# A change to a kernel

A Trainium2 kernel in raw Bass. Each change is traced through the code before it is run; then its result is given, and at the end why.

## The inputs

From the reference program:

~~~python
D_MODEL = 1024
BATCH = 1
SEQ = 1024
DEPTH = 1
DEC_BATCH = 1
DEC_SEQ = 64
PAST_LEN = 1024
CHUNK = 64
QUERY_BLOCK = 128
MIX_WIDTH = D_MODEL
RET_HEADS = 4
RET_HEAD_DIM = MIX_WIDTH // 2 // RET_HEADS
RET_WIDTH = RET_HEADS * RET_HEAD_DIM
RET_ROPE_THETA = 10000.0
ATT_HEADS = 8
ATT_HEAD_DIM = (MIX_WIDTH - RET_WIDTH) // ATT_HEADS
ATT_WIDTH = ATT_HEADS * ATT_HEAD_DIM
ATT_KV_HEADS = 2
ATT_ROT_DIM = ATT_HEAD_DIM // 4
ATT_ROPE_THETA = 500000.0
IDX_HEADS = 8
IDX_DIM = 64
IDX_ROT_DIM = IDX_DIM // 4
MAX_TOPK = 256
NORM_EPS = 1e-6
SPLIT_SIZES = (RET_WIDTH, RET_WIDTH, RET_WIDTH, RET_WIDTH,
               ATT_WIDTH, ATT_KV_HEADS * ATT_HEAD_DIM, ATT_KV_HEADS * ATT_HEAD_DIM, ATT_WIDTH,
               IDX_HEADS * IDX_DIM, IDX_DIM, IDX_HEADS)
D_IN = sum(SPLIT_SIZES)
SPLIT_POINTS = tuple(sum(SPLIT_SIZES[:i + 1]) for i in range(len(SPLIT_SIZES) - 1))
kernel_name = "hybrid_retention_dsa_stream_step"
_drawn_inputs = setup_inputs
def setup_inputs(seed: int = 0) -> dict:
    key = jax.random.key(seed)
    ks = jax.random.split(key, 11)
    f32 = jnp.float32
    return {
        'x_prompt': jax.random.normal(ks[0], (BATCH, SEQ, D_MODEL), f32),
        'x_sample': jax.random.normal(ks[1], (DEC_BATCH, DEC_SEQ, D_MODEL), f32),
        'state_ret': 0.05 * jax.random.normal(ks[2], (DEPTH, DEC_BATCH, RET_HEADS, RET_HEAD_DIM, RET_HEAD_DIM), f32),
        'cache_k': jax.random.normal(ks[3], (DEPTH, DEC_BATCH, PAST_LEN, ATT_KV_HEADS, ATT_HEAD_DIM), f32),
        'cache_v': jax.random.normal(ks[4], (DEPTH, DEC_BATCH, PAST_LEN, ATT_KV_HEADS, ATT_HEAD_DIM), f32),
        'cache_kidx': jax.random.normal(ks[5], (DEPTH, DEC_BATCH, PAST_LEN, IDX_DIM), f32),
        'norm_g': 1.0 + 0.05 * jax.random.normal(ks[6], (DEPTH, D_MODEL), f32),
        'w_in': jax.random.normal(ks[7], (DEPTH, D_MODEL, D_IN), f32) * (D_MODEL ** -0.5),
        'ret_gn_g': 1.0 + 0.05 * jax.random.normal(ks[8], (DEPTH, RET_WIDTH), f32),
        'w_out': jax.random.normal(ks[9], (DEPTH, MIX_WIDTH, D_MODEL), f32) * (MIX_WIDTH ** -0.5),
        'final_g': 1.0 + 0.05 * jax.random.normal(ks[10], (D_MODEL,), f32),
    }
def setup_inputs(seed=0):
    import zlib
    import numpy as np
    out = dict(_drawn_inputs(seed))
    spreads = {}
    factors = {'ret_gn_g': 3.006, 'cache_k': 2.672}
    for name, (base, spread) in spreads.items():
        noise = np.random.default_rng([zlib.crc32(name.encode()), seed]).standard_normal(out[name].shape)
        drawn = base * np.exp(spread * noise) if base else spread * noise
        out[name] = __import__('jax').numpy.asarray(drawn.astype(out[name].dtype))
    for name, factor in factors.items():
        out[name] = (out[name] * factor).astype(out[name].dtype)
    return out
~~~

## The kernel

This version passes the check below. Parts that the changes do not touch are left out, as marked.

~~~python
from contextlib import ExitStack
from math import erf, sqrt
import numpy as np
import concourse.bass as bass
from concourse import mybir
F32 = mybir.dt.float32
F32R = mybir.dt.float32r
BF16 = mybir.dt.bfloat16
ALU = mybir.AluOpType
ACT = mybir.ActivationFunctionType
AX_X = mybir.AxisListType.X
P = 128
D = 1024
KD = D // P
SEQ, DEC, PAST = 1024, 64, 1024
CHUNK = 64
NT = SEQ // P
TILES = NT + 1
SAMPLE = NT
RH, RD = 4, 128
AH, HD, KVH = 8, 64, 2
IH = 8
# ... lines 23 to 26 left out
BW = 512
# ... lines 28 to 50 left out
def attention_order(t):
    scores = lambda h: [("score", h, c) for c in range(len(chunks_of(t)))]
    groups = range(len(groups_of(t)))
    order, last, exps = scores(0) + scores(1) + [("exp", 0, 0)], None, 1
# ... lines 55 to 58 left out
    for h in range(heads):
        for g in groups:
# ... lines 61 to 63 left out
            last = (h, g)
# ... lines 65 to 79 left out
PRODUCTS = 3 * KD
# ... lines 81 to 107 left out
def constants():
# ... lines 109 to 122 left out
    decay = np.stack([np.where(seen, np.exp(g * np.abs(n - m)), 0.0) for g in lg], 1)
    first = (m < DEC) & (n < 2 * DEC)
    decay_s = np.stack([np.where(first, np.exp(g * np.abs(n % DEC - m)), 0.0) for g in lg], 1)
    from_start = np.stack([np.broadcast_to(np.exp(g * (np.arange(P) + 1)), (P, P)) for g in lg], 1)
# ... lines 127 to 149 left out
def hybrid_stream_step(nc, x_prompt, x_sample, state_ret, cache_k, cache_v, cache_kidx, norm_g, w_in,
# ... lines 151 to 153 left out
    xp, xs = x_prompt[0], x_sample[0]
    w_rows = w_in[0].rearrange("(k p) n -> p k n", p=P)
    wo_rows = w_out[0].rearrange("(k p) n -> p k n", p=P)
    gn_row = ret_gn_g
    fg_row = final_g.rearrange("(a d) -> a d", a=1)
# ... lines 159 to 165 left out
    att_mem = nc.dram_tensor("attended", (TILES * P, BW), F32).ap()
    ret_mem = nc.dram_tensor("retained", (TILES * P, BW), F32).ap()
    xT_mem = nc.dram_tensor("turned_x", (TILES * P, 2, D), F32).ap()
    with ExitStack() as ctx:
        place = [(nc.sbuf_base + 63) // 32 * 32]
        def sb(name, shape, dt=F32, at=None):
            size = int(np.prod(shape[1:])) * (2 if dt == BF16 else 4)
            where = place if at is None else at
            t = nc.alloc_sbuf_tensor_at(name, shape, dt, offset=where[0])
            where[0] += (size + 31) // 32 * 32
            return t
        SLOTS = 4
# ... lines 178 to 181 left out
        at = [where_slots + (SLOTS - 1) * w_bytes]
        early = [sb(f"early{g}", [P, EARLY, BW], at=at) for g in range(2)]
        at = [where_slots + (2 * SLOTS - 1) * w_bytes]
        early += [sb(f"early{g}", [P, EARLY, BW], at=at) for g in range(2, 4)]
        STAGES = 3
# ... lines 187 to 193 left out
        stats = sb("stats", [P, 2, 6])
# ... lines 195 to 197 left out
        rstd = sb("rstd", [P, 4])
        x_sq = sb("x_sq", [P, 2])
        x_rstd = sb("x_rstd", [P, 1])
        xin = sb("xin", [P, D])
        xT = sb("xT", [P, 2, KD, P], F32R)
        xT_hi, xT_lo = xT[:, 0], xT[:, 1]
# ... lines 204 to 231 left out
        ao = probs[0][:, 0:BW]
        assert place[0] <= nc.sbuf_usable_end, place[0]
        at = [phase_start]
        rq_row, rk_row, rv_row = (sb(f"{x}_row", [P, RH, RD], at=at) for x in ("rq", "rk", "rv"))
        rtmp = sb("rtmp", [P, RH, RD], at=at)
        kd_row = sb("kd_row", [P, RH, RD], at=at)
# ... lines 238 to 253 stand in the diff
        drained = [ctx.enter_context(nc.semaphore(f"drained{b}")) for b in range(NB)]
        def sem(name):
            return ctx.enter_context(nc.semaphore(name))
        const_in = sem("const_in")
        x_in = sem("x_in")
        stage_in = [sem(f"stage_in{i}") for i in range(STAGES)]
# ... lines 260 to 265 left out
        stat_done = sem("stat_done")
        ms_ready = sem("ms_ready")
        rstd_ready = sem("rstd_ready")
        xn_ready = sem("xn_ready")
# ... lines 270 to 275 stand in the diff
        q_roped = sem("q_roped")
        kv_roped = sem("kv_roped")
        kv_stored = sem("kv_stored")
# ... lines 279 to 286 left out
        ones_ready = sem("ones_ready")
        value_done = sem("value_done")
        topk_step = sem("topk_step")
# ... lines 290 to 295 stand in the diff
        kd_ready = sem("kd_ready")
        rqd_ready = sem("rqd_ready")
        squared = sem("squared")
        ro_stored = sem("ro_stored")
        state_zero = sem("state_zero")
        state_stored = sem("state_stored")
        mix_in = sem("mix_in")
        y_in = sem("y_in")
        mixed_ready = sem("mixed_ready")
        y_ready = sem("y_ready")
        y_stored = sem("y_stored")
        fg_in = sem("fg_in")
        uses = [0] * NB
        use = {}
        turn = [0]
        def take(key, b=None):
            if b is None:
# ... lines 313 to 368 left out
        def of(key):
            return bank[bank_use(key)[0]]
# ... lines 371 to 373 left out
        def wait_drained(eng, key):
            b, n = bank_use(key)
            eng.wait_ge(drained[b], n + 1)
# ... lines 377 to 382 left out
        def drains(key):
            return drained[bank_use(key)[0]], 1
# ... lines 385 to 413 left out
        def wait_value(eng, no):
            if no >= 0:
                if isinstance(value_no[no], int):
                    eng.wait_ge(value_done, value_no[no])
                else:
                    wait_filled(eng, value_no[no])
# ... lines 420 to 437 left out
            return 2 * t + 2
        def stat_no(what, t):
            return 1 + t if what == "y" else t
# ... lines 441 to 448 stand in the diff
        items = (slot_items(0, "iq") + slot_items(1, "kv") + slot_items(2, "aq") + slot_items(3, "rq")
                 + [(None, "ci", 0)]
                 + slot_items(0, "rk") + slot_items(2, "rv") + slot_items(1, "rg")
                 + slot_items(3, "ag") + slot_items(0, "wo0") + slot_items(2, "wo1"))
        COLS = {"iq": [(C_IQ, 0, BW)], "kv": [(C_IK, 0, HD), (C_AK, HD, 2 * KVH * HD), (C_IW, HD + 2 * KVH * HD, IH)],
                "aq": [(C_AQ, 0, BW)], "rq": [(C_RQ, 0, BW)], "rk": [(C_RK, 0, BW)], "rv": [(C_RV, 0, BW)],
                "rg": [(C_RG, 0, BW)], "ag": [(C_AG, 0, BW)], "wo0": [(0, 0, BW)], "wo1": [(BW, 0, BW)]}
        item_no = {(w, k): i for i, (_, w, k) in enumerate(items)}
# ... lines 457 to 474 left out
        SLOT = {w: slot for slot, w, _ in items}
        WIDTH = {w: sum(c[2] for c in COLS[w]) for w in COLS}
# ... lines 477 to 484 left out
        def _(sp):
            def load(i):
                slot, w, k = items[i]
                buf, (done, _) = raw(i), staged[i]
                if i >= N_EARLY + STAGES:
                    slot2, w2, k2 = items[i - STAGES]
                    if slot2 is None:
                        wait_filled(sp, ("turn_ci", 0))
                    else:
                        sp.wait_ge(w_split, split_no[w2, k2])
                if w == "ci":
                    sp.dma_start(buf[:].rearrange("p (b d) -> p b d", d=HD), ic).then_inc(done, 16)
                else:
                    rows = wo_rows if w.startswith("wo") else w_rows
                    for src, dst, n in COLS[w]:
                        sp.dma_start(buf[:, dst:dst + n], rows[:, k, src:src + n]).then_inc(done, 16)
            def load_early(w):
                for k in range(0, KD, EARLY):
                    i = item_no[w, k]
                    if i >= 4 * EARLY:
                        _, w2, k2 = items[i - 3 * EARLY - 1]
                        sp.wait_ge(w_split, split_no[w2, k2])
# ... lines 507 to 509 left out
            def load_x(t):
                if t:
                    wait_filled(sp, ("x1", "A", t - 1))
                for half in range(2):
                    src = xs if t == SAMPLE else xp[t * P + half * DEC:t * P + (half + 1) * DEC, :]
                    sp.dma_start(xin[half * DEC:(half + 1) * DEC, :], src).then_inc(x_in, 16)
            def store_turned(t):
                wait_drained(sp, ("x1", "A", t))
                sp.dma_start(xT_mem[t * P:(t + 1) * P, :, :], xT_raw)\
                  .then_inc(xT_stored, 16)
            def load_turned(phase, t):
                for half in range(2):
                    if isinstance(t, int) and (phase, t) == ("R", 0):
                        if half == 0:
                            wait_filled(sp, ("aq", "A", SAMPLE))
# ... lines 525 to 543 stand in the diff
            sp.dma_start(ident[:], identity).then_inc(const_in, 16)
            sp.dma_start(fold_t[:], fold).then_inc(const_in, 16)
            sp.dma_start(rope_t[:], rope_att.rearrange("p (t n) -> p t n", n=2 * ROT)).then_inc(const_in, 16)
            load_early("iq")
# ... lines 548 to 553 left out
            for t in range(2, TILES):
                load_x(t)
                for i in {4: (27, 28), 5: (29, 30), 6: (31,), 7: (32,)}.get(t, ()):
                    load(i)
                store_turned(t - 1)
            store_turned(SAMPLE)
            for i in range(item_no["rk", 0], item_no["rk", STAGES]):
                load(i)
# ... lines 562 to 590 stand in the diff
                pe.wait_ge(xn_ready, t + 1)
                for half in range(2):
                    key = (f"x{half}", "A", t)
                    wait_free(pe, key)
                    for j in range(4):
                        k = 4 * half + j
                        mm = pe.transpose(of(key)[:, j * P:(j + 1) * P], xin[:, k * P:(k + 1) * P], ident[:])
                    mm.then_inc(*fills(key))
            def product(key, slot, width, hi, lo, w=None, part=(0, PRODUCTS), x=None, last=False):
                if part[0] == 0:
                    wait_free(pe, key)
                out = of(key)[:, 0:width]
# ... lines 603 to 609 stand in the diff
                    if w and which == 0:
                        pe.wait_ge(w_split, split_no[w, k])
                    mm = pe.matmul(out, (lo if which == 2 else hi)[:, k, :],
                                   (w_lo if which == 1 else w_hi)[slot][:, k, 0:width],
                                   start=(i == 0), stop=(i == PRODUCTS - 1))
                    if last and i == PRODUCTS // 2 - 1:
# ... lines 616 to 623 stand in the diff
                    mm = pe.transpose(of(key)[:, j * P:(j + 1) * P], rows[:, j * P:(j + 1) * P], ident[:])
                mm.then_inc(*fills(key))
            def turn_heads(key, row, heads):
                wait_free(pe, key)
                for j, h in enumerate(heads):
                    mm = pe.transpose(of(key)[:, j * P:(j + 1) * P], row[:, h].rearrange("p a d -> p (a d)"), ident[:])
# ... lines 630 to 679 left out
            def attend(t):
# ... lines 681 to 684 left out
                for kind, h, n in attention_order(t):
# ... lines 686 to 704 left out
                    else:
# ... lines 706 to 710 left out
                        for j, (blk, rows) in enumerate(groups_of(t)[n]):
                            last = blk == len([1 for g in groups_of(t) for _ in g]) - 1
# ... lines 713 to 741 left out
            def retain(t, st, ahead, first=False):
# ... lines 743 to 764 left out
                if isinstance(t, int) and t == SAMPLE:
                    pe.wait_ge(r_const_in, R_CONSTS)
# ... lines 767 to 779 left out
            def project_r(name, t, first=False):
                project(name, f"r{name}", "R", t, first, x=("spill", spill_no("R", t)) if name == "q" else None,
                        last=(name == "v"))
            def retain_tile(t, first=False):
                retain(t, state, (lambda: project_r("q", t + 1), lambda: project_r("k", t + 1),
                                  lambda: project_r("v", t + 1)), first)
            for name in "qkv":
                project_r(name, 0, True)
            retain_tile(0, True)
# ... lines 789 to 797 stand in the diff
                    pe.wait_ge(mixed_ready, 2 * t + half + 1)
                    turn_rows((f"turn{half}", "O", t), mixed[:, half * BW:(half + 1) * BW], 4)
            def out_tile(t, first=False, gates=True, t_last=False):
# ... lines 801 to 815 left out
        def _(act):
            def round_w(w, k):
                i = item_no[w, k]
                act.wait_ge(*staged[i])
                if w == "rq":
                    act.wait_ge(w_split, N_EARLY)
                if w in slot_free:
                    wait_filled(act, slot_free[w])
                g = ones8 if w.startswith("wo") else g_in
                act.activation(w_hi[SLOT[w]][:, k, 0:WIDTH[w]], raw(i)[:, 0:WIDTH[w]],
                               ACT.Identity, scale=g[:, k:k + 1]).then_inc(w_rounded, 1)
            def hi(key, dst, src=None):
                wait_filled(act, key)
                act.copy(dst, of(key)[:] if src is None else src).then_inc(hi_ready, 1)
# ... lines 830 to 832 left out
            def square_x(t):
                act.wait_ge(x_in, 32 * (t + 1))
                act.activation(probs[1][:, 0:D], xin[:], ACT.Square, accum_out=x_sq[:, 0:1]).then_inc(x_squared, 1)
# ... lines 836 to 839 left out
            def hi_cached_indexer():
                key = ("turn_ci", 0)
                wait_filled(act, key)
                for b in range(2):
                    for to in range(2):
                        ins = act.copy(cached_blocks(kiT_hi, b, half_rows(to)),
                                       of(key)[half_rows(b), :].rearrange("p (j n) -> p j n", n=P))
                ins.then_inc(hi_ready, 1)
            def hi_cached_keys(half):
                key = ("turn_ck", half)
                wait_filled(act, key)
                for g in range(KVH):
                    for to in range(2):
                        ins = act.copy(kT_hi[half_rows(to), g, half * BW:(half + 1) * BW], of(key)[half_rows(g), :])
# ... lines 854 to 895 left out
            def attend(t):
                for kind, h, g in attention_order(t):
# ... lines 898 to 905 left out
                    elif kind == "turn":
# ... lines 907 to 912 left out
                        if full:
                            ins = act.copy(pT[n % 2][:, 0:len(full), :],
                                           of(key)[:, 0:len(full) * P].rearrange("p (j n) -> p j n", n=P))
                        if len(full) < len(grp):
                            ins = act.copy(pT[n % 2][0:grp[-1][1], len(full), :],
# ... lines 918 to 934 left out
            for t in range(TILES):
                for kind, h, c in index_order(t):
                    if kind == "scale":
                        act.wait_ge(x_rstd_ready, t + 1)
                        act.activation(xin[:], xin[:], ACT.Identity, scale=x_rstd[:, 0:1]).then_inc(xn_ready, 1)
# ... lines 940 to 948 left out
                if searched(t):
                    n = keys_of(t)
                    if t == SAMPLE:
                        for c, (a, b) in enumerate(chunks_of(t)):
                            wait_filled(act, ("fold", c))
                            act.copy(idx[:, a:b], of(("fold", c))[:, 0:b - a]).then_inc(*drains(("fold", c)))
# ... lines 955 to 957 left out
                    no = len([x for x in range(t) if searched(x)])
                    act.activation(work[:, 0:n], idx[:, 0:n], ACT.Identity, accum_out=total).then_inc(index_summed, 1)
                    act.wait_ge(index_summed, 2 * no + 1)
# ... lines 961 to 975 left out
                if 2 <= t <= 5:
                    for k in range(2 * t - 4, 2 * t - 2):
                        round_w("rq", k)
            attend(SAMPLE)
# ... lines 980 to 988 stand in the diff
                key = ("turn_q", "R", t)
                wait_filled(act, key)
                act.copy(rqT[:].rearrange("p h d -> p (h d)"), of(key)[:]).then_inc(*drains(key))
                key = ("turn_k", "R", t)
                wait_filled(act, key)
                act.copy(rkT[:].rearrange("p h d -> p (h d)"), of(key)[:]).then_inc(*drains(key))
            def square(t):
                key = ("out", "R", t)
                wait_filled(act, key)
                if not (isinstance(t, int) and t == 0):
                    act.wait_ge(ro_stored, 16 * t)
                for h in range(RH):
# ... lines 1001 to 1026 stand in the diff
                for half, name in enumerate(("rg", "ag")):
                    key = (name, "O", t)
                    wait_filled(act, key)
                    if not (isinstance(t, int) and t == 0):
                        act.wait_ge(mixed_ready, 2 * t - 1 + half)
                    act.activation(gate[:, half * BW:(half + 1) * BW], of(key)[:], ACT.Silu)\
                       .then_inc(*drains(key))
# ... lines 1034 to 1047 left out
            wait_filled(act, ("y1", "O", NT - 1))
            hi_mixed(SAMPLE)
        @block.vector
        def _(dve):
            def split_w(w, k):
                i = item_no[w, k]
                dve.wait_ge(w_rounded, split_no[w, k])
                g = ones8 if w.startswith("wo") else g_in
                dve.scalar_tensor_tensor(
                    out=w_lo[SLOT[w]][:, k, 0:WIDTH[w]], in0=raw(i)[:, 0:WIDTH[w]],
# ... lines 1058 to 1067 stand in the diff
                dve.wait_ge(stat_done, STAT * no + 2)
                dve.scalar_tensor_tensor(out=mean2[:], in0=parts[:, :, 2], scalar=4.0 / D, in1=mean2[:],
                                         op0=ALU.mult, op1=ALU.add).then_inc(stat_done, 1)
                dve.wait_ge(stat_done, STAT * no + 3)
                dve.tensor_reduce(mean_sq[:, 0:1], mean2[:], AX_X, ALU.add).then_inc(stat_done, 1)
                dve.wait_ge(stat_done, STAT * no + 4)
                dve.tensor_scalar(mean_sq[:, 1:2], mean_sq[:, 0:1], 0.25, EPS, ALU.mult, ALU.add)\
# ... lines 1075 to 1081 stand in the diff
                dve.wait_ge(hi_ready, hi_index)
                dve.tensor_tensor(dst, of(key)[:] if src is None else src, hi.bitcast(F32), ALU.subtract)\
                   .then_inc(*drains(key))
            def lo_queries(name, t, dst):
                key = (name, "A", t)
                for a in range(2):
                    dve.wait_ge(hi_ready, hi_no(f"{name}{a}", "A", t))
                    ins = dve.tensor_tensor(packed(t, dst, a, half_rows(1 - a)), turned_heads(t, key, a),
                                            packed(t, dst, a, half_rows(a)).bitcast(F32), ALU.subtract)
                ins.then_inc(*drains(key))
            def lo_cached_indexer():
                key = ("turn_ci", 0)
                dve.wait_ge(hi_ready, hi_no("ci", "A", NT - 1))
                for b in range(2):
                    for to in range(2):
                        ins = dve.tensor_tensor(cached_blocks(kiT_lo, b, half_rows(to)),
                                                of(key)[half_rows(b), :].rearrange("p (j n) -> p j n", n=P),
                                                cached_blocks(kiT_hi, b, half_rows(b)).bitcast(F32), ALU.subtract)
                ins.then_inc(*drains(key))
            def lo_cached_keys(half):
# ... lines 1102 to 1104 left out
                for g in range(KVH):
                    for to in range(2):
                        ins = dve.tensor_tensor(kT_lo[half_rows(to), g, s], of(key)[half_rows(g), :],
                                                kT_hi[half_rows(g), g, s].bitcast(F32), ALU.subtract)
                ins.then_inc(*drains(key))
# ... lines 1110 to 1115 left out
            def step(ins):
                steps[0] += 1
                ins.then_inc(topk_step, 1)
                dve.wait_ge(topk_step, steps[0])
            def add_index(t):
                dve.wait_ge(kv_roped, t + 1)
                for kind, h, c in index_order(t):
# ... lines 1123 to 1129 left out
                    if h == 0:
                        ins = dve.tensor_scalar(idx[:, a:b], of(key)[:, 0:b - a], iw_s[:, 0:1], None, ALU.mult)
                    else:
                        wait_drained(dve, ("index", h - 1, c, t))
                        ins = dve.scalar_tensor_tensor(out=idx[:, a:b], in0=of(key)[:, 0:b - a],
# ... lines 1135 to 1140 left out
            def search(t, i):
                n = keys_of(t)
                no = t - len([x for x in range(TILES) if not searched(x)])
# ... lines 1144 to 1282 left out
            def rotate(t, name, row, table, ready):
# ... lines 1284 to 1292 left out
                for a in range(2):
                    ins = dve.tensor_tensor(tm[:, :, a, :], x[:, :, 1 - a, :], sin.broadcast_to([P, RH, half]), ALU.mult)
                ins.then_inc(*drains(key))
                wait_drained(dve, key)
                dve.tensor_tensor(ro_[:, :, 0, :], ro_[:, :, 0, :], tm[:, :, 0, :], ALU.subtract)
                dve.tensor_tensor(ro_[:, :, 1, :], ro_[:, :, 1, :], tm[:, :, 1, :], ALU.add).then_inc(ready, 1)
# ... lines 1299 to 1310 left out
            def decay_scores(t, table):
# ... lines 1312 to 1315 left out
                dve.tensor_tensor(rsT[:].rearrange("p h d -> p (h d)"), of(key)[:],
                                  table[:].rearrange("p h d -> p (h d)"), ALU.mult).then_inc(*drains(key))
            def retain(t, st, length):
# ... lines 1319 to 1321 left out
                for h in range(RH):
                    ins = dve.scalar_tensor_tensor(out=st[:, h, :], in0=st[:, h, :],
                                                   scalar=float(np.exp(LOG_GAMMA[h] * length)),
                                                   in1=of(key)[:, h * RD:(h + 1) * RD], op0=ALU.mult, op1=ALU.add)
                ins.then_inc(*drains(key))
                key = ("out", "R", t)
                dve.wait_ge(squared, t + 1)
                dve.tensor_scalar(group_sq[:], group_sq[:], 1.0 / RD, EPS, ALU.mult, ALU.add).then_inc(ms_ready, 1)
                dve.wait_ge(rstd_ready, power_no("retained", t) + 1)
                for h in range(RH):
                    ins = dve.scalar_tensor_tensor(out=ro[:, h, :], in0=of(key)[:, h * RD:(h + 1) * RD],
                                                   scalar=rstd[:, h:h + 1], in1=gn_t[:, h * RD:(h + 1) * RD],
                                                   op0=ALU.mult, op1=ALU.mult)
                ins.then_inc(*drains(key))
            def retain_tile(t):
                rotate_q(t + 1)
# ... lines 1338 to 1368 stand in the diff
            def mix(t):
                dve.wait_ge(mix_in, 32 * (t + 1))
                for half_, name in enumerate(("rg", "ag")):
                    s = slice(half_ * BW, (half_ + 1) * BW)
                    wait_drained(dve, (name, "O", t))
                    dve.tensor_tensor(mixed[:, s], mixed[:, s], gate[:, s], ALU.mult).then_inc(mixed_ready, 1)
            def lo_mixed(t):
                for half_ in range(2):
# ... lines 1377 to 1395 stand in the diff
                output(t)
            dve.wait_ge(fg_in, 16)
            mix(0)
            for k in range(4, KD):
                split_w("wo0", k)
            lo_mixed(0)
            for k in range(KD):
                split_w("wo1", k)
            mix(1)
            output(0)
            with dve.Fori(1, NT - 1) as t:
                out_tile(t)
            lo_mixed(NT - 1)
# ... lines 1409 to 1415 stand in the diff
                pool.wait_ge(ms_ready, no + 1)
                src = mean_sq[:, 1:2] if width == 1 else group_sq[:]
                pool.tensor_tensor(rstd[:, 0:width], src, cst[:, 8:9].broadcast_to([P, width]), ALU.pow)\
                    .then_inc(rstd_ready, 1)
            steps = [0]
            guesses = [0]
            def step(ins):
                steps[0] += 1
                ins.then_inc(rope_step, 1)
                pool.wait_ge(rope_step, steps[0])
            def rotate(rows, heads, t):
# ... lines 1427 to 1431 left out
                for s in range(2):
                    sin = rope_t[:, t, ROT + s * h2:ROT + (s + 1) * h2].unsqueeze(1).broadcast_to([P, heads, h2])
                    ins = pool.tensor_tensor(b[:, :, s * h2:(s + 1) * h2], x[:, :, (1 - s) * h2:(2 - s) * h2], sin,
# ... lines 1435 to 1450 left out
            def rotate_kv(t):
                pool.wait_ge(rowed, t + 1)
                ins = rotate(kv_row[:].rearrange("p h a d -> p (h a) d"), 2 * (1 + KVH), t)
# ... lines 1454 to 1457 left out
                if t == SAMPLE:
                    w = iw_row[:].rearrange("p (j a) -> p a j", a=2)
                    for a in range(2):
                        r = slice(a * DEC, (a + 1) * DEC)
                        ins = pool.tensor_scalar(iw_s[r, 0:IH // 2], w[r, a, :], scale, None, ALU.mult)
                else:
                    ins = pool.tensor_scalar(iw_s[:], iw_row[:], scale, None, ALU.mult)
# ... lines 1465 to 1468 left out
                rows = slice(t * P, t * P + n) if t != SAMPLE else slice(0, DEC)
# ... lines 1470 to 1477 left out
            def guess_threshold(t, no):
                pool.wait_ge(index_summed, 2 * (no + 1))
# ... lines 1480 to 1490 left out
                pool.tensor_tensor(above, above, mean, ALU.add).then_inc(guessed, 1)
            def store_attended(t):
                wait_drained(pool, ("attended", t))
                if t != SAMPLE:
                    pool.dma_start(att_mem[t * P:(t + 1) * P, :], ao).then_inc(ao_stored, 16)
                    return
                for copy in range(2):
                    rows = att_mem[t * P + copy * DEC:t * P + (copy + 1) * DEC, :]
                    for a in range(2):
                        pool.dma_start(rows.rearrange("t (j a d) -> t j a d", a=2, d=HD)[:, :, a, :],
                                       ao[a * DEC:(a + 1) * DEC, 0:AH // 2 * HD].rearrange("p (j d) -> p j d", d=HD))\
                            .then_inc(ao_stored, 16)
# ... lines 1503 to 1506 left out
            for t in range(TILES):
                no = len([x for x in range(t) if searched(x)])
# ... lines 1509 to 1517 left out
                if searched(t):
                    pool.wait_ge(far_ready, no + 1)
                    pool.partition_all_reduce(any_far, far, P, bass.bass_isa.ReduceOp.max).then_inc(any_ready, 1)
                if t:
                    store_attended(t - 1)
                if t + 2 < TILES:
                    power_x(t + 2)
# ... lines 1525 to 1541 stand in the diff
                    wait_filled(pool, ("kv", "R", t - 1))
                pool.tensor_tensor(kd_row[:], rk_row[:], cst[:, col:col + RH].unsqueeze(2).broadcast_to([P, RH, RD]),
                                   ALU.mult).then_inc(kd_ready, 1)
            def decay_queries(t):
                wait_drained(pool, ("turn_q", "R", t))
                if not (isinstance(t, int) and t == 0):
                    wait_filled(pool, ("out", "R", t - 1))
                pool.tensor_tensor(rqdT[:], rqT[:], start_t[:], ALU.mult).then_inc(rqd_ready, 1)
            def store_ro(t):
                wait_drained(pool, ("out", "R", t))
                pool.dma_start(ret_mem[bass.ds(t * P, P), :], ro[:].rearrange("p h d -> p (h d)"))\
                    .then_inc(ro_stored, 16)
            def retain_tile(t):
                decay_queries(t)
                decay_rows(t + 1, 0)
# ... lines 1557 to 1564 stand in the diff
            with pool.Fori(1, NT - 1) as t:
                retain_tile(t)
            decay_queries(NT - 1)
            decay_rows(SAMPLE, 4)
            power(power_no("retained", NT - 1), 4)
            store_ro(NT - 1)
            wait_drained(pool, ("kv", "R", NT - 1))
            pool.dma_start(ret_p[0, 0].rearrange("h d e -> d h e"), state[:]).then_inc(state_stored, 16)
            decay_queries(SAMPLE)
            def load_mix(t):
                rows = bass.ds(t * P, P)
                pool.dma_start(mixed[:, 0:BW], ret_mem[rows, :]).then_inc(mix_in, 16)
                pool.dma_start(mixed[:, BW:D], att_mem[rows, :]).then_inc(mix_in, 16)
            def finish(t, more=True):
                if more:
# ... lines 1580 to 1590 stand in the diff
            store_ro(SAMPLE)
            wait_drained(pool, ("kv", "R", SAMPLE))
            pool.dma_start(ret_s[0, 0].rearrange("h d e -> d h e"), state_s[:]).then_inc(state_stored, 16)
            finish(0)
            with pool.Fori(1, NT - 1) as t:
                finish(t)
# ... lines 1597 to 1603 stand in the diff
        "w_out", "final_g"]
_OUTS = [(1, SEQ, D), (1, DEC, D), (1, 1, RH, RD, RD), (1, 1, SEQ, KVH, HD), (1, 1, SEQ, KVH, HD), (1, 1, SEQ, HD),
         (1, 1, RH, RD, RD), (1, 1, DEC, KVH, HD), (1, 1, DEC, KVH, HD), (1, 1, DEC, HD)]
# ... lines 1607 to 1621 left out
~~~

## The check

Each version is built for the chip and then run in the instruction-level simulator with its race detector on. The run must end, and the outputs must be finite and agree with the reference within bounds. A version can fail by a data race, a semaphore race, a deadlock, NaN or inf, wrong values, a read of memory that it has not written, or a refusal by the build. The simulator fills memory that was never written with NaN and refuses most reads of bytes that still belong to an earlier tile. The race detector takes semaphore waits and drains, with what follows from them, as order. Queue order serves between TensorE's matmuls and transposes, except in the row-tile case below; on another engine it does not order a compute instruction's write after an earlier compute instruction's read, whatever the distance. It also counts as data races, when nothing orders them, two engines on one PSUM bank and 32-partition quadrant, reads included; two matmuls from different row tiles of one tiling mode into one bank and quadrant; and two Pool instructions in which different Q7 cores both read or both write the same 16 partitions, the cores being counted from each operand's start partition. A wait on an engine's compute instruction covers its earlier compute instructions. Most reads of SBUF or PSUM bytes last written under another tensor's name are refused, padding included.

## Change 1, to the kernel above

~~~diff
--- before.py
+++ after.py
@@ -238,16 +238,18 @@
         rqT, rkT, rqdT = (sb(f"{x}T", [P, RH, P], at=at) for x in ("rq", "rk", "rqd"))
         rsT = sb("rsT", [P, RH, P], at=at)
         state = sb("state", [P, RH, RD], at=at)
-        state_s = sb("state_s", [P, RH, RD], at=at)
+        dec_t, start_t, dec_s = (sb(n, [P, RH, P], at=at) for n in ("dec_t", "start_t", "dec_s"))
         ro = sb("ro", [P, RH, RD], at=at)
-        dec_t, dec_s, start_t = (sb(n, [P, RH, P], at=at) for n in ("dec_t", "dec_s", "start_t"))
         gn_t = sb("gn_t", [P, BW], at=at)
         rot_r = sb("rot_r", [P, 4, RD // 2], at=at)
         gate = sb("gate", [P, D], at=at)
         mixed = sb("mixed", [P, D], at=at)
+        fg_t = sb("fg_t", [P, D], at=at)
+        at_x = list(at)
         mT_hi, mT_lo = (sb(f"mT_{x}", [P, KD, P], F32R, at=at) for x in ("hi", "lo"))
+        xT_0 = sb("xT_0", [P, 2, KD, P], F32R, at=at_x)
         y_row = sb("y_row", [P, D], at=at)
-        fg_t = sb("fg_t", [P, D], at=at)
+        state_s = sb("state_s", [P, RH, RD], at=at)
         assert at[0] <= nc.sbuf_usable_end, at[0]
         bank = [ctx.enter_context(nc.psum_tensor(f"bank{b}", [P, BW], F32)) for b in range(NB)]
         filled = [ctx.enter_context(nc.semaphore(f"filled{b}")) for b in range(NB)]
@@ -270,6 +272,7 @@
         xT_stored = sem("xT_stored")
         xT_in = [sem(f"xT_in{half}") for half in range(2)]
         xT_half_used = sem("xT_half_used")
+        xT_0_in = sem("xT_0_in")
         hi_ready = sem("hi_ready")
         rowed = sem("rowed")
         rope_step = sem("rope_step")
@@ -290,6 +293,7 @@
         exped = sem("exped")
         ao_step = sem("ao_step")
         ao_stored = sem("ao_stored")
+        r_early_in = sem("r_early_in")
         r_const_in = sem("r_const_in")
         rot_in = sem("rot_in")
         rq_ready, rk_ready = sem("rq_ready"), sem("rk_ready")
@@ -441,8 +445,9 @@
         def power_no(what, t):
             return {"A": 0, "retained": 1, "y": 1 + TILES}[what] + t
         def spill_no(phase, t):
-            return t + (TILES if phase == "O" else 0)
-        R_CONSTS = 16 * 5
+            return t + (TILES - 1 if phase == "O" else 0)
+        R_EARLY = 16 * 2
+        R_CONSTS = 16 * 3
         AO_STORES = 16 * (NT + 4)
         def slot_items(slot, what):
             return [(slot, what, k) for k in range(KD)]
@@ -525,19 +530,27 @@
                             sp.wait_ge(xT_stored, 16 * TILES)
                     elif half == 0:
                         sp.wait_ge(xT_half_used, spill_no(phase, t))
-                    elif isinstance(t, int) and t == 0:
+                    elif isinstance(t, int) and (phase, t) == ("O", 1):
                         wait_filled(sp, ("v", "R", SAMPLE))
                     else:
                         wait_filled(sp, ("v" if phase == "R" else "ag", phase, t - 1))
                     s = slice(half * BW, (half + 1) * BW)
                     sp.dma_start(xT_raw[:, :, s],
                                  xT_mem[bass.ds(t * P, P), :, s]).then_inc(xT_in[half], 16)
+            def load_first_gated():
+                sp.wait_ge(ao_stored, AO_STORES)
+                sp.dma_start(xT_0[:].bitcast(F32).rearrange("p a k n -> p a (k n)"), xT_mem[0:P, :, :])\
+                  .then_inc(xT_0_in, 16)
             def load_y(t):
                 if not (isinstance(t, int) and t == 0):
-                    sp.wait_ge(y_stored, 16 * t)
+                    sp.wait_ge(y_stored, 32 * t)
                 for half in range(2):
-                    src = xs if isinstance(t, int) and t == SAMPLE else xp[bass.ds(t * P + half * DEC, DEC), :]
+                    src = xp[bass.ds(t * P + half * DEC, DEC), :]
                     sp.dma_start(y_row[half * DEC:(half + 1) * DEC, :], src).then_inc(y_in, 16)
+            def load_y_sample():
+                sp.wait_ge(mixed_ready, 2 * TILES)
+                for half in range(2):
+                    sp.dma_start(gate[half * DEC:(half + 1) * DEC, :], xs).then_inc(y_in, 16)
             load_x(0)
             sp.dma_start(cst[:], small).then_inc(const_in, 16)
             sp.dma_start(g_in[:], norm_g).then_inc(const_in, 16)
@@ -562,29 +575,29 @@
             load_turned("R", 0)
             wait_filled(sp, ("x1", "A", SAMPLE))
             sp.dma_start(xin[:].rearrange("p (b n) -> p b n", n=P), kc).then_inc(ck_in, 16)
-            for i in range(item_no["rk", STAGES], item_no["rg", STAGES]):
+            for i in range(item_no["rk", STAGES], item_no["rg", 2 * STAGES]):
                 load(i)
             load_turned("R", 1)
-            for k in range(STAGES, KD):
+            for k in range(2 * STAGES, KD):
                 load(item_no["rg", k])
             with sp.Fori(2, TILES) as t:
                 load_turned("R", t)
-            load_turned("O", 0)
-            for k in range(KD):
+            load_first_gated()
+            for k in range(2 * STAGES):
+                load(item_no["ag", k])
+            load_turned("O", 1)
+            for k in range(2 * STAGES, KD):
                 load(item_no["ag", k])
             load_y(0)
-            for k in range(KD - 1):
-                load(item_no["wo0", k])
-            load_turned("O", 1)
-            load(item_no["wo0", KD - 1])
-            for k in range(KD):
-                load(item_no["wo1", k])
+            for w in ("wo0", "wo1"):
+                for k in range(KD):
+                    load(item_no[w, k])
             load_turned("O", 2)
             with sp.Fori(3, TILES) as t:
                 load_y(t - 2)
                 load_turned("O", t)
-            for t in (NT - 1, SAMPLE):
-                load_y(t)
+            load_y(NT - 1)
+            load_y_sample()
         @block.tensor
         def _(pe):
             def turn_x(t):
@@ -603,7 +616,9 @@
                 for i in range(*part):
                     k, which = i // 3, i % 3
                     if x and which == 0 and k % 4 == 0:
-                        if x[0] == "spill":
+                        if x[0] == "first":
+                            pe.wait_ge(xT_0_in, 16)
+                        elif x[0] == "spill":
                             pe.wait_ge(xT_in[k // 4], 16 * (x[1] + 1))
                         else:
                             wait_drained(pe, (f"{x[0]}{k // 4}", *x[1:]))
@@ -616,8 +631,9 @@
                         mm.then_inc(xT_half_used, 1)
                 if part[1] == PRODUCTS:
                     mm.then_inc(*fills(key))
-            def project(name, w, phase, t, first, part=(0, PRODUCTS), x=None, last=False):
-                product((name, phase, t), SLOT[w], WIDTH[w], xT_hi, xT_lo, w if first else None, part, x, last)
+            def project(name, w, phase, t, first, part=(0, PRODUCTS), x=None, last=False, of_x=xT):
+                product((name, phase, t), SLOT[w], WIDTH[w], of_x[:, 0], of_x[:, 1], w if first else None, part, x,
+                        last)
             def turn_rows(key, rows, n):
                 wait_free(pe, key)
                 for j in range(n):
@@ -789,9 +805,15 @@
             with pe.Fori(1, NT) as t:
                 retain_tile(t)
             def gate_r(t, first=False):
-                project("rg", "rg", "O", t, first, x=("spill", spill_no("O", t)))
+                if first:
+                    project("rg", "rg", "O", t, True, x=("first",), of_x=xT_0)
+                else:
+                    project("rg", "rg", "O", t, False, x=("spill", spill_no("O", t)))
             def gate_a(t, first=False):
-                project("ag", "ag", "O", t, first, last=True)
+                if first:
+                    project("ag", "ag", "O", t, True, of_x=xT_0)
+                else:
+                    project("ag", "ag", "O", t, False, last=True)
             retain(SAMPLE, state_s, (lambda: gate_r(0, True), lambda: None, lambda: gate_a(0, True)))
             def turn_mixed(t):
                 for half in range(2):
@@ -980,9 +1002,7 @@
             def retained(t):
                 key = ("v", "R", t)
                 wait_filled(act, key)
-                if isinstance(t, int) and t == 0:
-                    act.wait_ge(ao_stored, AO_STORES)
-                else:
+                if not (isinstance(t, int) and t == 0):
                     wait_filled(act, ("out", "R", t - 1))
                 act.copy(rv_row[:].rearrange("p h d -> p (h d)"), of(key)[:]).then_inc(*drains(key))
             def turned(t):
@@ -1001,26 +1021,30 @@
                     ins = act.activation(ro[:, h, :], of(key)[:, h * RD:(h + 1) * RD], ACT.Square,
                                          accum_out=group_sq[:, h:h + 1])
                 ins.then_inc(squared, 1)
+            for k in range(3):
+                round_w("rg", k)
             retained(0)
             turned(0)
-            for k in range(4):
+            for k in range(3, 6):
                 round_w("rg", k)
             square(0)
             retained(1)
-            for k in range(4, KD):
+            for k in range(6, KD):
                 round_w("rg", k)
             with act.Fori(1, NT - 1) as t:
                 turned(t)
                 square(t)
                 retained(t + 1)
             turned(NT - 1)
-            for k in range(4):
+            for k in range(3):
                 round_w("ag", k)
             square(NT - 1)
             retained(SAMPLE)
-            for k in range(4, KD):
+            for k in range(3, 6):
                 round_w("ag", k)
             turned(SAMPLE)
+            for k in range(6, KD):
+                round_w("ag", k)
             for k in range(4):
                 round_w("wo0", k)
             def gates(t):
@@ -1058,10 +1082,9 @@
                     scalar=g[:, k:k + 1], in1=w_hi[SLOT[w]][:, k, 0:WIDTH[w]].bitcast(F32),
                     op0=ALU.mult, op1=ALU.subtract).then_inc(w_split, 1)
             STAT = 4
-            def mean_square(rows, no):
-                for half in range(2):
-                    ins = dve.bn_stats(stats[:, half, :], rows[:, half * BW:(half + 1) * BW])
-                ins.then_inc(stat_done, 1)
+            def half_stats(rows, half):
+                return dve.bn_stats(stats[:, half, :], rows[:, half * BW:(half + 1) * BW])
+            def mean_square(no):
                 parts = stats[:].rearrange("p a (b c) -> p (a b) c", c=3)
                 dve.wait_ge(stat_done, STAT * no + 1)
                 dve.tensor_tensor(mean2[:], parts[:, :, 1], parts[:, :, 1], ALU.mult).then_inc(stat_done, 1)
@@ -1075,7 +1098,9 @@
                    .then_inc(ms_ready, 1)
             def normalise(t):
                 dve.wait_ge(x_in, 32 * (t + 1))
-                mean_square(xin, stat_no("A", t))
+                half_stats(xin, 0)
+                half_stats(xin, 1).then_inc(stat_done, 1)
+                mean_square(stat_no("A", t))
                 dve.wait_ge(rstd_ready, power_no("A", t) + 1)
                 dve.tensor_scalar(xin[:], xin[:], rstd[:, 0:1], None, ALU.mult).then_inc(xn_ready, 1)
             def lo(key, hi_index, dst, hi, src=None):
@@ -1338,31 +1363,35 @@
                 decay_scores(t, dec_t)
                 rotate_k(t + 1)
                 retain(t, state, P)
-            dve.wait_ge(ao_stored, AO_STORES)
             dve.memset(state[:], 0.0).then_inc(state_zero, 1)
+            for k in range(3):
+                split_w("rg", k)
             dve.wait_ge(state_zero, 1)
             rotate_q(0)
             rotate_k(0)
-            dve.wait_ge(r_const_in, R_CONSTS)
+            dve.wait_ge(r_early_in, R_EARLY)
             rotate_q(1)
             decay_scores(0, dec_t)
-            for k in range(4):
+            for k in range(3, 6):
                 split_w("rg", k)
             rotate_k(1)
+            dve.wait_ge(r_const_in, R_CONSTS)
             retain(0, state, P)
-            for k in range(4, KD):
+            for k in range(6, KD):
                 split_w("rg", k)
             with dve.Fori(1, NT - 1) as t:
                 retain_tile(t)
             rotate_q(SAMPLE)
             decay_scores(NT - 1, dec_t)
             rotate_k(SAMPLE)
-            for k in range(4):
+            for k in range(3):
                 split_w("ag", k)
             retain(NT - 1, state, P)
-            for k in range(4, KD):
+            for k in range(3, 6):
                 split_w("ag", k)
             decay_scores(SAMPLE, dec_s)
+            for k in range(6, KD):
+                split_w("ag", k)
             for k in range(4):
                 split_w("wo0", k)
             retain(SAMPLE, state_s, DEC)
@@ -1377,19 +1406,22 @@
                     s = slice(4 * half_, 4 * half_ + 4)
                     lo((f"turn{half_}", "O", t), hi_no(f"turn{half_}", "O", t),
                        mT_lo[:, s, :].rearrange("p k n -> p (k n)"), mT_hi[:, s, :].rearrange("p k n -> p (k n)"))
-            def output(t):
+            def output(t, row=y_row):
                 dve.wait_ge(y_in, 32 * (t + 1))
                 for half_ in range(2):
                     s = slice(half_ * BW, (half_ + 1) * BW)
                     key = (f"y{half_}", "O", t)
                     wait_filled(dve, key)
-                    dve.tensor_tensor(y_row[:, s], of(key)[:], y_row[:, s], ALU.add).then_inc(*drains(key))
+                    dve.tensor_tensor(row[:, s], of(key)[:], row[:, s], ALU.add).then_inc(*drains(key))
+                    wait_drained(dve, key)
+                    ins = half_stats(row, half_)
+                ins.then_inc(stat_done, 1)
+                mean_square(stat_no("y", t))
+                dve.wait_ge(rstd_ready, power_no("y", t) + 1)
                 for half_ in range(2):
-                    wait_drained(dve, (f"y{half_}", "O", t))
-                mean_square(y_row, stat_no("y", t))
-                dve.wait_ge(rstd_ready, power_no("y", t) + 1)
-                dve.scalar_tensor_tensor(out=y_row[:], in0=y_row[:], scalar=rstd[:, 0:1], in1=fg_t[:],
-                                         op0=ALU.mult, op1=ALU.mult).then_inc(y_ready, 1)
+                    s = slice(half_ * BW, (half_ + 1) * BW)
+                    dve.scalar_tensor_tensor(out=row[:, s], in0=row[:, s], scalar=rstd[:, 0:1], in1=fg_t[:, s],
+                                             op0=ALU.mult, op1=ALU.mult).then_inc(y_ready, 1)
             def out_tile(t):
                 lo_mixed(t)
                 mix(t + 1)
@@ -1409,7 +1441,7 @@
             mix(SAMPLE)
             lo_mixed(SAMPLE)
             output(NT - 1)
-            output(SAMPLE)
+            output(SAMPLE, gate)
         @block.gpsimd
         def _(pool):
             def power(no, width):
@@ -1525,17 +1557,18 @@
                 if t == SAMPLE:
                     pool.wait_ge(kv_stored, 48 * TILES)
                     pool.dma_start(v_sb[:, 0:NT, :], vc).then_inc(vcache_in, 16)
-            store_attended(SAMPLE)
-            pool.wait_ge(ao_stored, AO_STORES)
-            for dst, src in ((dec_t, decay), (dec_s, decay_sample), (start_t, from_start)):
-                pool.dma_start(dst[:].rearrange("p h n -> p (h n)"), src).then_inc(r_const_in, 16)
-            pool.dma_start(gn_t[:], gn_row.broadcast_to([P, BW]))\
-                .then_inc(r_const_in, 16)
-            pool.dma_start(state_s[:], state_ret[0, 0].rearrange("h d e -> d h e")).then_inc(r_const_in, 16)
-            pool.dma_start(fg_t[:], fg_row.broadcast_to([P, D])).then_inc(fg_in, 16)
             def load_angles(t):
                 pool.dma_start(rot_r[:].rearrange("p a d -> p (a d)"), rope_ret[bass.ds(t * P, P), :])\
                     .then_inc(rot_in, 16)
+            load_angles(0)
+            for dst, src in ((dec_t, decay), (start_t, from_start)):
+                pool.dma_start(dst[:].rearrange("p h n -> p (h n)"), src).then_inc(r_early_in, 16)
+            pool.dma_start(fg_t[:], fg_row.broadcast_to([P, D])).then_inc(fg_in, 16)
+            store_attended(SAMPLE)
+            pool.dma_start(gn_t[:], gn_row.broadcast_to([P, BW]))\
+                .then_inc(r_const_in, 16)
+            pool.dma_start(dec_s[:].rearrange("p h n -> p (h n)"), decay_sample).then_inc(r_const_in, 16)
+            pool.dma_start(state_s[:], state_ret[0, 0].rearrange("h d e -> d h e")).then_inc(r_const_in, 16)
             def decay_rows(t, col):
                 pool.wait_ge(rk_ready, t + 1)
                 if not (isinstance(t, int) and t == 0):
@@ -1557,8 +1590,7 @@
                 load_angles(t + 2)
                 power(power_no("retained", t), 4)
                 store_ro(t)
-            load_angles(0)
-            pool.wait_ge(r_const_in, R_CONSTS)
+            pool.wait_ge(r_early_in, R_EARLY)
             decay_rows(0, 0)
             load_angles(1)
             retain_tile(0)
@@ -1580,11 +1612,13 @@
                     wait_filled(pool, ("turn1", "O", t))
                     load_mix(t + 1)
                 power(power_no("y", t), 1)
-                pool.wait_ge(y_ready, t + 1)
-                if isinstance(t, int) and t == SAMPLE:
-                    pool.dma_start(y_sample[0], y_row[0:DEC, :]).then_inc(y_stored, 16)
-                else:
-                    pool.dma_start(y_prompt[0, bass.ds(t * P, P), :], y_row[:]).then_inc(y_stored, 16)
+                for half in range(2):
+                    s = slice(half * BW, (half + 1) * BW)
+                    pool.wait_ge(y_ready, 2 * t + half + 1)
+                    if isinstance(t, int) and t == SAMPLE:
+                        pool.dma_start(y_sample[0, :, s], gate[0:DEC, s]).then_inc(y_stored, 16)
+                    else:
+                        pool.dma_start(y_prompt[0, bass.ds(t * P, P), s], y_row[:, s]).then_inc(y_stored, 16)
             pool.wait_ge(ro_stored, 16 * NT)
             load_mix(0)
             power(power_no("retained", SAMPLE), 4)
@@ -1597,7 +1631,7 @@
             pool.wait_ge(ro_stored, 16 * TILES)
             finish(NT - 1)
             finish(SAMPLE, more=False)
-            pool.wait_ge(y_stored, 16 * TILES)
+            pool.wait_ge(y_stored, 32 * TILES)
             pool.wait_ge(state_stored, 32)
             pool.wait_ge(kv_stored, 48 * TILES)
 _INS = ["x_prompt", "x_sample", "state_ret", "cache_k", "cache_v", "cache_kidx", "norm_g", "w_in", "ret_gn_g",
~~~

### Trace

1. Hunks, in order.
 - Layout: `state_s` moves to the end, `dec_t`/`start_t`/`dec_s` follow `state`, and `fg_t` moves ahead of `mT`. The new `xT_0` overlays `mT_hi`/`mT_lo` through `at_x`.
 - Semaphores: `xT_0_in` and `r_early_in` are new. `R_EARLY` is 32, `R_CONSTS` is 48, and `spill_no("O", t)` becomes t + 8.
 - SP: `load_first_gated`, `load_y` (waits `32 * t`), a new `load_y_sample` into `gate`, and a new order of the `rg`, `ag`, `wo0`, `wo1` loads.
 - PE: the "first" source; `gate_r(0)` and `gate_a(0)` read `xT_0`.
 - ACT: `retained(0)` loses its `ao_stored` wait; the `rg` and `ag` rounds are regrouped 3/3/2.
 - DVE: `half_stats`/`mean_square` are split, the `ao_stored` wait goes, the splits are regrouped, and `output` takes a row and writes in halves.
 - Pool: early constant loads ahead of `store_attended(SAMPLE)`; y stores in halves, with a final wait of `32 * TILES`.

2. Layout in bytes per partition from `phase_start`. Five rows take 10240; the three q/k turned buffers reach 16384, `rsT` 18432, `state` 20480, the three tables 26624, `ro` 28672, `gn_t` 30720, `rot_r` 31744, `gate` 35840, `mixed` 39936, `fg_t` 44032. `mT_hi` and `mT_lo` are 4096 each and end at 52224; `xT_0` is 2·8·128·4 = 8192, exactly the same span. `y_row` ends at 56320 and `state_s` at 58368. The total is the same set of sizes as before, so space is unchanged.

3. Is `xT_0` written before it is read, and read before `mT` overwrites it? `load_first_gated` waits `ao_stored` at `AO_STORES`, then fills all 8192 bytes under the name `xT_0`. Its source rows were stored before the `xT_stored, 16 * TILES` wait. PE waits `xT_0_in` 16 at k = 0 in `gate_r(0)`; `gate_a(0)` follows on PE. The first `mT_hi` copy needs turn0 of O 0, a PE fill issued after `gate_a(0)`, so that wait covers the matmuls. Closed.

4. Spill counts. R 0..8 make nine loads per half. O 1 waits `xT_half_used` at 9: the v products of R 0..8 increment nine times, and `gate_a(0)` no longer passes `last`. Its half 1 waits `("v", "R", SAMPLE)`. PE then asks `xT_in` for 16·(9+1) = 160, the tenth load. O 2 asks for `xT_half_used` 10, supplied by `gate_a(1)`; O 8 asks 16. The counts hold.

5. Does the new load order deadlock?
 - rg 3..5 wait the splits of rg 0..2, which DVE performs before `rotate_q(0)`, and ACT rounds those before `retained(0)`.
 - rg 6 waits split rg 3, after `decay_scores(0)`; SP's earlier `load_turned("R", 1)` needs only v R 0. `retain(0)` needs `square(0)`, which follows rounds 3..5, all loaded by then.
 - ag 0 waits split rg 5; ag 3..5 wait ag 0..2, split before `retain(NT - 1)`.
 - ag 6 and 7 follow O 1, which needs v R 8, a product in the look-ahead of `retain(7)`. `decay_scores(SAMPLE)` depends on `turned(SAMPLE)`, which precedes rounds 6 and 7 on ACT.
 - wo1 splits occur before `mix(1)`, and O 2 is loaded after the wo1 loads. Tile 1's input was loaded earlier.
 No cycle appears in the printed lines.

6. Constants. `r_early_in` gets two DMAs, 32 in total, waited by DVE before `decay_scores` and by Pool before `decay_queries`. `r_const_in` gets three DMAs: 48. DVE waits it before `retain(0)` reads `gn_t`, and PE waits it at SAMPLE for `state_s`. `fg_t` has `fg_in`. Sums agree.

7. The early writes land on phase A memory. `load_angles(0)`, `dec_t`, `start_t` and `fg_t` are issued before Pool waits for the last attended tile, and `gn_t`, `dec_s`, `state_s` are issued while the `ao` stores may still be reading `probs[0]`. Are these offsets free by then? The phase A allocations at those offsets and the value of `phase_start` are in left-out lines, so this cannot be decided either way. The same holds for `rv_row` and `state` without `ao_stored`.

8. Statistics and output on DVE. `half_stats(row, 0)` follows the drain wait for the add of half 0; half 1 likewise, and the second increments `stat_done` once. `mean_square` adds three, so STAT = 4 per number holds. The two final multiplies give two `y_ready` per tile, and Pool waits 2t+1 and 2t+2. Tile 0 gives 1 and 2; tile 8 gives 17 and 18. For `rstd`, the next power is issued after the second of these. Closed.

9. `y_stored`: two stores of 16 per tile make 32. `load_y(1)` waits 32 and `load_y(7)` waits 224, exactly tiles 0..6, since tile 7 cannot be stored before its load. The final 288 is the whole total, so overlap of tiles 7 and 8 there is harmless.

10. Is the sample row free in `gate`? `load_y_sample` waits `mixed_ready` at 2·9 = 18, the last increment of `mix(SAMPLE)`, the last reader of `gate`. The ACT writes precede that. Both 64-row halves are written before `output(SAMPLE, gate)`. The bytes themselves are safe.

11. `y_in` is still one semaphore for both destinations. Each load adds 2·16. Tiles 0..6 bring it to 224, and `output(6)` has consumed that before the y_stored wait of `load_y(7)` is met. `load_y(7)` then issues two DMAs (to 256). SP next executes `load_y_sample`, whose only wait is `mixed_ready` ≥ 18. Formerly the sample load waited `y_stored` for eight tiles, which put it after `output(7)`; that wait has gone.

12. Does anything now put the sample loads after the wait of `output(7)`? The DVE tail is `lo_mixed(NT - 1)`, `mix(SAMPLE)`, `lo_mixed(SAMPLE)`, `output(NT - 1)`. So 18 is reached before `output(NT - 1)` begins with `dve.wait_ge(y_in, 32 * (t + 1))`, that is 256. SP never waits for the completion of `load_y(7)`. Four DMAs worth 64 can therefore be in flight together from 224. The wait for 256 can be met by the sample's two, or a mixture, with part of `y_row` not landed.

13. Would one SP queue close it? The Trainium skill's DMA page says completion is not FIFO per issuing engine, that two DMAs in flight sharing one semaphore can satisfy the earlier wait too soon, and that each in-flight slot needs its own semaphore. The queue gives no closure. No printed line orders the increments.

14. Weighing. The memory overlap of step 7 is undecidable from what is printed; counts, xT_0 and load order close. The definite fault is `y_in`: the sample's increments are unordered with the wait for 256. It also makes the `y_row` read unprotected, but the ambiguous wait comes first and follows from program structure. The forecast is a semaphore race on `y_in` near the end.

Verdict before the run: it fails with a semaphore race (chance of passing: 9 in 100).

### Result

The version failed with a semaphore race.

~~~text
SemaphoreRace: DVE (I-7430) waits for semaphore $171 y_in >= 256, which can be met by SP (I-393) (incremented it to 240), SP (I-394) (incremented it to 256) and also by SP (I-396) (incremented it to 272), SP (I-397) (incremented it to 288): on hardware the wait may pass after either.
~~~

## Trying a fix

Steps 11 and 12 found this fault. SP I-393 and I-394 are `load_y(NT - 1)`, raising `y_in` to 256; I-396 and I-397 are `load_y_sample`, raising it to 288; DVE I-7430 is the 256 wait of `output(NT - 1)`. The sample loads need ordering after the first pair's completion.

~~~diff
--- before.py
+++ after.py
@@ -550,4 +550,5 @@
             def load_y_sample():
                 sp.wait_ge(mixed_ready, 2 * TILES)
+                sp.wait_ge(y_in, 32 * NT)
                 for half in range(2):
                     sp.dma_start(gate[half * DEC:(half + 1) * DEC, :], xs).then_inc(y_in, 16)
~~~

SP now issues the sample DMAs only after `y_in` reaches 32 * 8 = 256, so their increments follow both that the DVE wait counts. The loads being awaited are already issued, and nothing they need lies behind the new wait, so no cycle arises. Space and counts are unchanged, and the sample still loads into `gate` without waiting for tile 7's store. The remaining risk is the undecided early writes over phase A memory. Chance of passing: 86 in 100.

The patched version passed the check.

The run confirms that ordering the sample DMAs after `y_in` reaches 256 removes the race; the patched version was not run on a chip. This cures the fault: only tile 7's increments can now meet that DVE wait. It gives up the overlap of the two loads, whose destinations `y_row` and `gate` are disjoint. A separate semaphore for the sample's load, waited for in `output(SAMPLE, gate)`, would keep it.

## Why change 1 failed

An increment that a wait does not count is safe when it is ordered after that wait, or after the increments that the wait counted. Before the change, the sample's load waited for `y_stored` at 16·8, so it followed tile 7's store and with it the DVE wait.

A chip is exposed too (not run): by the rule of the Trainium skill's DMA page that step 13 cites, `y_row` could be read before it lands.

The trace in hindsight. The trace's forecast was right. Step 11 saw that the sample's load lost its `y_stored` order, step 12 decided the case and step 13 gave the rule. Recounted: `xT_0` is 8192 bytes and the layout ends at 58368; phase O's `xT_half_used` waits run from 9 to 16; `y_stored` totals 288. Step 7 rested on left-out phase A lines; the patched version keeps those early writes and passes, so the check raises no objection to them; the left-out lines that would show why are not printed, and no chip was run. Step 10's finding that `gate` itself is free stands, since the patched version keeps that wait and destination.

To carry over. When the wait ahead of a DMA is loosened or removed, whether or not its destination changes, check whether its completion semaphore still counts an earlier load that may be in flight; if so, an earlier wait that does not count this DMA can be met by the wrong DMA.
